# Transformer block: gated branches, top-k attention, and routed mixture of experts

A Trainium2 kernel in Tile, and a series of changes to it. Each change is traced through the code, then its result is given.

The kernel computes three gated branches (a gated MLP, gated linear attention and top-k softmax attention), then an output projection, a router and expert MLPs with an overflow path. A Python job list issues the projections in chunks: each chunk calls `need` for its weight units, advances the `Weave` by one tick and then prefetches, and generators such as `gla`, `attend` and `mod_rows` run at most one stage per tick. Large SBUF tiles share the tags `Y`, `YB`, `MG`, `T1`, `T2`, `T3` and `E` with one or two slots each, weights stream through three `raw` buffers, and matmul results use three `mm` and five `ms` banks. Most products are three float32r matmuls on high and low parts that ScalarE and VectorE or GpSimd split. Tile derives the semaphores from the tile accesses, and a slot passes to the next tile of its tag once every access of the old one has finished.

## The inputs

The reference program's inputs, by name, type and shape:

~~~text
x: float32 [1, 512, 1024]
c: float32 [1, 1024]
w_mod: float32 [1, 1024, 6144]
b_mod: float32 [1, 6144]
g_norm1: float32 [1, 1024]
g_norm2: float32 [1, 1024]
w_in: float32 [1, 1024, 7508]
gmlp_ln_g: float32 [1, 512]
gmlp_ln_b: float32 [1, 512]
gmlp_w_s: float32 [1, 4, 128, 128]
gmlp_b_s: float32 [1, 4, 128]
gla_w_gate2: float32 [1, 16, 256]
gla_b_gate: float32 [1, 256]
gla_norm_g: float32 [1, 128]
dsa_qnorm_g: float32 [1, 128]
dsa_knorm_g: float32 [1, 128]
rel_bias: float32 [32, 4]
w_branch: float32 [1, 3, 512, 1024]
b_branch_gate: float32 [1, 3, 1024]
w_out: float32 [1, 1024, 1024]
w_group: float32 [1, 1024, 4]
b_group: float32 [1, 4]
w_router: float32 [1, 1024, 16]
b_router: float32 [1, 16]
w_exp_gate: float32 [1, 16, 1024, 256]
w_exp_up: float32 [1, 16, 1024, 256]
w_exp_down: float32 [1, 16, 256, 1024]
~~~

## The kernel

This version passes the check below. Parts that the changes do not touch are left out, as marked.

~~~python
import math
from contextlib import ExitStack
from types import SimpleNamespace
import numpy as np
import concourse.bass as bass
import concourse.tile as tile
from concourse import mybir
from concourse.bass import ds
from concourse._compat import with_exitstack
FT = mybir.dt.float32
FR = mybir.dt.float32r
I32 = mybir.dt.int32
AF = mybir.ActivationFunctionType
OP = mybir.AluOpType
AX = mybir.AxisListType
PSUM = bass.MemoryType.PSUM
DRAM = bass.MemoryType.DRAM
S = 512
D = 1024
NT = 4
EPS = 1e-6
TOPK = 128
NEG = -1e30
OFF = -3e38
TILES_T = (["sp", "iq0", "iq1"] + [f"gq{i}" for i in range(2)] + [f"gk{i}" for i in range(2)]
           + [f"au{i}" for i in range(4)] + [f"ga{i}" for i in range(24)])
COLS = {"au": 0, "av": 512, "gq": 1024, "gk": 1280, "gv": 1536, "gr": 2048, "lr": 2560, "dq": 2576,
        "dk": 3088, "dv": 3600, "iq": 4112, "ik": 4368, "iw": 4432, "ga": 4436}
TOK = [n + str(i) for n in ("gv", "gr", "av", "dq", "dk", "dv") for i in range(2)]
C_IOTA, C_TOK, C_KC, C_KT, C_KE, C_KO, C_LST = 0, 128, 132, 181, 229, 278, 327
C_END = 455
LV = [1, 2, 4, 8, 16, 32, 64]
def constants():
# ... lines 34 to 67 left out
    oh = (np.arange(32)[:, None] == bucket[::-1][None, :]).astype(np.float32)
    return np.eye(128, dtype=np.float32), c, neg, oh, tl
def lay_out(a):
    f = {k: np.ascontiguousarray(v) for k, v in a.items()}
# ... lines 72 to 113 left out
    o["w_ed"] = f["w_exp_down"][0]
    return o
PV_G1, PV_SH, PV_SC, PV_BG, PV_Q, PV_K, PV_C, PV_G2 = 0, 8, 16, 24, 48, 49, 50, 58
def bcast(ap, n, off=0, p=128):
    return bass.AP(tensor=ap.tensor, offset=ap.offset + off, ap=[[0, p], [1, n]])
class Weave:
    def __init__(self):
        self.q, self.t, self.n = [], 0, 0
    def start(self, gen, delay=0):
        self.q.append((self.t + delay, self.n, gen))
        self.n += 1
    def tick(self):
        due = sorted(e for e in self.q if e[0] <= self.t)
        self.q = [e for e in self.q if e[0] > self.t]
        for _, n, g in due:
            d = next(g, None)
            if d is not None:
                self.q.append((self.t + d, n, g))
        self.t += 1
    def drain(self):
        while self.q:
            self.tick()
@with_exitstack
def trunk(ctx: ExitStack, tc: tile.TileContext, I, out, dbg=None):
    nc = tc.nc
    dbg = dbg or {}
    def dump(name, ap):
        if name in dbg:
            nc.sync.dma_start(dbg[name], ap)
    V, A, G, T, SY = nc.vector, nc.scalar, nc.gpsimd, nc.tensor, nc.sync
    consts = ctx.enter_context(tc.tile_pool(name="consts", bufs=1))
    dram = ctx.enter_context(tc.tile_pool(name="dram", bufs=1, space=DRAM))
    pmm = ctx.enter_context(tc.tile_pool(name="pmm", bufs=3, space=PSUM))
    pms = ctx.enter_context(tc.tile_pool(name="pms", bufs=5, space=PSUM))
    sm = ctx.enter_context(tc.tile_pool(name="sm", bufs=2))
    ph1 = ExitStack()
    def pool(name, st=ph1, bufs=1, side="left"):
        return st.enter_context(tc.tile_pool(name=name, bufs=bufs, side=side, reuse_waits="tile"))
    bt_ = pool("bt_", ctx)
    bp = pool("bp")
    sp_ = pool("sp_", bufs=9)
    wps = ExitStack()
    mp = pool("mp", wps)
    ws = pool("ws", wps, bufs=4)
    hps = ExitStack()
    c1 = pool("c1", hps)
    hp = pool("hp", hps, side="right")
    ctx.enter_context(tc.manual_schedule())
    BUFS = {"Y": 2, "YB": 2, "MG": 2, "T1": 1, "T2": 1, "T3": 1, "E": 2}
    def bank(name="ms"):
        return (pmm if name == "mm" else pms).tile([128, 512], FT, name="bank_" + name)
    def sml(name="s"):
        return sp_.tile([128, 512], FT, name=name, tag="s")
    def big(tag, name, dt=FT, n=2048):
        return {"Y": mp, "YB": mp, "T1": bp, "T2": bp}.get(tag, bt_).tile([128, n], dt, name=name, tag=tag, bufs=BUFS[tag])
    def pair(tag, name):
        return [big(tag, name + x, FR).rearrange("p (k t) -> p k t", k=4) for x in "hl"]
    def mm3(o, l, r, first, last):
        for i, (a, b) in enumerate(((0, 0), (0, 1), (1, 0))):
            T.matmul(o, l[a], r[b], start=first and i == 0, stop=last and i == 2)
    def rsqrt(dst, src, scale, n):
        t = sm.tile([128, n], FT, name="rs_t", tag="rs_t", bufs=3)
        V.tensor_scalar(t, src, scale, EPS, OP.mult, OP.add)
        G.tensor_tensor(dst, t, mhalf[:, 0:n], OP.pow)
    def split(hi, lo, src, eng=None, scale=None):
        if scale is None:
            A.activation(hi, src, AF.Copy)
            (eng or V).tensor_tensor(lo, src, hi.bitcast(FT), OP.subtract)
        else:
            A.activation(hi, src, AF.Copy, scale=scale)
            V.scalar_tensor_tensor(lo, src, scale, hi.bitcast(FT), OP.mult, OP.subtract)
    ident = consts.tile([128, 128], FT, name="ident")
    pv = consts.tile([128, 66], FT, name="pv")
    A.dma_start(pv, I["pv"])
    A.dma_start(ident, I["id"])
    mhalf = consts.tile([128, 16], FT, name="mhalf")
    ones_c = consts.tile([128, 128], FT, name="ones_c")
    G.memset(mhalf, -0.5)
    G.memset(ones_c, 1.0)
    xt_ = [big("T3", "xa"), big("E", "xb")]
    xts = [xt_[ti // 2][:, (ti % 2) * 1024:(ti % 2) * 1024 + 1024] for ti in range(NT)]
    for ti in range(NT):
        SY.dma_start(xts[ti], I["x"][ti * 128:(ti + 1) * 128])
    wmr, first_raw = [], {}
    def load_mod(dc):
        t = big(("Y", "YB")[dc % 2], "wmod").rearrange("p (k h c) -> p k h c", k=8, h=2)
        a = I["w_mod"]
        for h in range(2):
            SY.dma_start(t[:, :, h, :], bass.AP(tensor=a.tensor, offset=a.offset + dc * 128 + 1024 * h,
                                                ap=[[8 * 6144, 128], [6144, 8], [1, 128]]))
        wmr.append(t)
    def load_unit(src, k):
        raw = ws.tile([128, 1024], FT, name="raw", bufs=3)
        SY.dma_start(raw.rearrange("p (k c) -> p k c", k=k), src)
        return raw
    def split_unit(raw, k, hl=None, eng=None):
        hi, lo = hl or (ws.tile([128, 1024], FR, name="whi"), ws.tile([128, 1024], FR, name="wlo"))
        split(hi, lo, raw, eng)
        return [t.rearrange("p (k c) -> p k c", k=k) for t in (hi, lo)]
    def first_load(i):
        first_raw[i] = load_unit(I["w_t"][i].rearrange("p (k c) -> p k c", k=8), 8)
    mgt = [big("MG", f"mg_{i}", FR) for i in range(2)]
    fu = {}
    def first_split(i):
        hl = None if i < 4 else [mgt[j][:, (i - 4) * 1024:(i - 3) * 1024] for j in range(2)]
        fu[i] = split_unit(first_raw[i], 8, hl, G)
# ... lines 220 to 223 left out
    th = sm.tile([128, 8], FT, name="c_th")
    A.activation(th, pv[:, PV_C:PV_C + 8], AF.Tanh, scale=0.5)
    c_act = consts.tile([128, 8], FT, name="c_act")
    V.scalar_tensor_tensor(th, th, 1.0, pv[:, PV_C:PV_C + 8], OP.add, OP.mult)
    V.tensor_scalar(c_act, th, 0.5, None, OP.mult)
    bsc = consts.tile([128, 8], FT, name="bsc")
    V.tensor_scalar(bsc, pv[:, PV_SC:PV_SC + 8], 1.0, None, OP.add)
    bgh = consts.tile([128, 24], FT, name="bgh")
    V.tensor_scalar(bgh, pv[:, PV_BG:PV_BG + 24], 0.5, None, OP.mult)
    gqk = consts.tile([128, 1], FT, name="gqk")
    V.tensor_tensor(gqk, pv[:, PV_Q:PV_Q + 1], pv[:, PV_K:PV_K + 1], OP.mult)
    hT = [hp.tile([128, 8, 512], FR, name="hTh"), hp.tile([128, 8, 512], FR, name="hTl")]
    xnT = [big("T1", "xnT0").rearrange("p (k t) -> p k t", k=4), big("T2", "xnT1").rearrange("p (k t) -> p k t", k=4)]
    ss = sm.tile([128, 4], FT, name="ss", bufs=1)
    rstd = sm.tile([128, 4], FT, name="rstd1", bufs=1)
    for ti in range(NT):
        scr = big("E", "scr", n=1024)
        A.activation(scr, xts[ti], AF.Square, accum_out=ss[:, ti:ti + 1])
        rsqrt(rstd[:, ti:ti + 1], ss[:, ti:ti + 1], 1.0 / D, 1)
        V.tensor_scalar(xts[ti], xts[ti], rstd[:, ti:ti + 1], None, OP.mult)
    def x_t(dc):
        b = bank()
        for ti in range(NT):
            T.transpose(b[:, ti * 128:(ti + 1) * 128], xts[ti][:, dc * 128:(dc + 1) * 128], ident)
        def evac():
            if dc % 2 or dc > 3:
                A.activation(xnT[dc // 4][:, dc % 4], b, AF.Copy)
            else:
                V.tensor_copy(xnT[dc // 4][:, dc % 4], b)
        return evac
    mods_ = {}
    def mod_gemv(dc):
# ... lines 256 to 267 left out
    def mod_apply(dc):
        md = mods_.pop(dc)
        mc = sm.tile([128, 2], FT, name="mc", bufs=3)
        V.tensor_scalar(mc[:, 0:1], md[:, 0:1], pv[:, PV_SH + dc:PV_SH + dc + 1], None, OP.add)
        V.tensor_scalar(mc[:, 1:2], md[:, 1:2], bsc[:, dc:dc + 1], pv[:, PV_G1 + dc:PV_G1 + dc + 1], OP.add, OP.mult)
        hf = sml("hf")
        A.activation(hf, xnT[dc // 4][:, dc % 4], AF.Identity, bias=mc[:, 0:1], scale=mc[:, 1:2])
        split(hT[0][:, dc], hT[1][:, dc], hf)
    sb = {}
    def first_mm(i, dc):
        if i not in sb:
            sb[i] = bank("mm" if i < 3 else "ms")
        mm3(sb[i], [x[:, dc] for x in fu[i]], [x[:, dc] for x in hT], dc == 0, dc == 7)
    def first_c(dc):
        n = min(2 * (dc + 1), 6)
        for i in range(n):
            for d in (range(dc + 1) if i >= n - 2 and dc < 3 else (dc,)):
                first_mm(i, d)
    loads = [(load_mod, 2), (first_load, 2), (first_load, 3), (load_mod, 3), (first_load, 4), (first_load, 5), (load_mod, 4),
             (load_mod, 5), (load_mod, 6), (load_mod, 7)]
    for dc in range(9):
# ... lines 289 to 294 left out
        if dc < 8:
            mod_gemv(dc)
        ev = [x_t(i) for i in {1: (3, 4), 2: (5,), 3: (6,), 4: (7,)}.get(dc, ())]
        if dc == 0:
            first_split(0)
# ... lines 300 to 308 left out
    TLr = c1.tile([128, 1280], FR, name="TLr")
    tl0 = big("E", "tl0")
    SY.dma_start(tl0, I["tl"])
    mk = c1.tile([128, 768], mybir.dt.uint8, name="mk")
    masks = [mk[:, 128 * i:128 * (i + 1)] for i in range(6)]
    neg0 = c1.tile([128, 128], FT, name="neg0")
# ... lines 315 to 319 left out
    gnb = c1.tile([128, 128], FT, name="gnb")
    SY.dma_start(gnb, bcast(I["gnorm"], 128))
    t5 = sml("t5")
    relt = sm.tile([32, 4], FT, name="relt", bufs=1)
    SY.dma_start(t5[0:32, :], I["t5"])
    SY.dma_start(relt, I["rel"])
    u_d = dram.tile([4, 640], FT, name="u_d")
    m_d = dram.tile([128, 4, 640], FT, name="m_d")
    mod_d = dram.tile([2, 1024], FT, name="mod_d")
    wv = Weave()
    R = SimpleNamespace()
    sc_t = [None]
    bg = []
    def fill(n):
        for _ in range(min(n, len(bg))):
            bg.pop(0)()
# ... lines 336 to 338 left out
    def add_units(lst):
        i0 = len(units)
        units.extend(lst)
        return list(range(i0, len(units)))
    def prefetch(upto_split, upto_load, maxs=1):
        while pos_["load"] < min(upto_load, len(units)) and pos_["load"] < pos_["split"] + 3:
            u = pos_["load"]
            uraw[u] = load_unit(*units[u][1:3])
            pos_["load"] += 1
        n = 0
        while pos_["split"] < min(upto_split, pos_["load"]) and n < maxs:
            u = pos_["split"]
            kind, src, k = units[u][:3]
# ... lines 352 to 357 left out
    def need(us):
        while us and pos_["split"] <= us[-1]:
            prefetch(us[-1] + 1, us[-1] + 3)
    rounds_per_tick = [1]
    def chunk(us, fn):
        need(us)
        wv.tick()
        fn()
        n, u = 0, us[-1] + 1
        while u < len(units) and n < 2:
            n += units[u][0] == "w"
            u += 1
        prefetch(u, u + 3)
        fill(rounds_per_tick[0])
    def job_t(name, evac):
        us = add_units([("w", I["w_t"][TILES_T.index(name)].rearrange("p (k c) -> p k c", k=8), 8)])
        def run():
            b = bank("mm")
            for hf in range(2):
                def go(hf=hf):
                    g = usplit[us[0]]
                    for kt in range(4 * hf, 4 * hf + 4):
                        mm3(b, [x[:, kt] for x in g], [x[:, kt] for x in hT], kt == 0, kt == 7)
                chunk(us, go)
            evac(b)
        jobs.append(run)
    def job_m(name, evac):
        i = 2 * TOK.index(name)
        us = add_units([("w", I["w_m"][i + q].rearrange("p (k c) -> p k c", k=4), 4) for q in range(2)])
        def run():
            for j in range(2):
                b = bank("mm")
                for t in range(2):
                    def go(t=t):
                        g = [usplit[u] for u in us]
                        ti = 2 * j + t
                        for kt in range(8):
                            mm3(b[:, t * 256:t * 256 + 256], [x[:, kt, ti * 128:(ti + 1) * 128] for x in hT],
                                [x[:, kt % 4] for x in g[kt // 4]], kt == 0, kt == 7)
                    chunk(us, go)
                evac(b.rearrange("p (t c) -> p t c", t=2), j)
        jobs.append(run)
    def job_a(hf, kt, q, fn):
        a = I["w_mod"]
        src = bass.AP(tensor=a.tensor, offset=a.offset + kt * 6144 + 2048 + 2048 * hf + 1024 * q, ap=[[8 * 6144, 128], [1, 1024]])
        add_units([(fn, src.rearrange("p (k c) -> p k c", k=1), 1)])
    def job_f(fn):
        jobs.append(fn)
    def go_all():
        while jobs:
            jobs.pop(0)()
    def indexer():
# ... lines 410 to 424 left out
        yield 1
        wv.start(gate_decay(gaug))
        iwb = bank()
        for ti in range(NT):
            T.transpose(iwb[:, 4 * ti:4 * ti + 4], iwT[32:36, ti * 128:(ti + 1) * 128], ident[32:36, 32:36])
        iw = c1.tile([128, 16], FT, name="iw")
# ... lines 431 to 435 left out
        uz = sm.tile([4, 128], FT, name="uz", bufs=1)
# ... lines 437 to 442 left out
        for ti in (1, 2, 3):
            wd = 128 * (ti + 1)
            sc = c1.tile([128, wd], FT, name=f"sc{ti}")
# ... lines 446 to 462 left out
            def rnd(sc=sc, r=0):
                m8 = sm.tile([128, 8], FT, name="m8", bufs=4)
                V.max(m8, sc)
                V.match_replace(sc, m8, sc, -3e38)
                if r == TOPK // 8 - 1:
                    V.tensor_scalar(sc, sc, -3e38, NEG, OP.not_equal, OP.mult)
            for r in range(TOPK // 8):
                lst.append((r, ti, rnd))
        for r, _, f in sorted(lst, key=lambda a: (a[0], a[1])):
            bg.append(lambda f=f, r=r: f(r=r))
    gqk_t = big("T1", "gqkT").rearrange("p (a h t) -> p a h t", a=2, h=2)
    st = {}
    def gate_decay(gaug):
        ghl = big("E", "ghl", FR).rearrange("p (a t c) -> p a t c", a=2, t=4)
        st["ghl"] = ghl
        ms = []
# ... lines 479 to 496 left out
    def gla():
# ... lines 498 to 512 left out
        def scale_qk(E, lv, half):
            B = (LV + [128, 256])[lv]
            e5 = E.rearrange("p (n u b) -> p n u b", u=2, b=B)
            for u in range(2):
                src = gqk_t[:, 1 - u, half].rearrange("p (n u b) -> p n u b", u=2, b=B)
                (V if u else G).tensor_tensor(e5[:, :, u, :], e5[:, :, u, :], src[:, :, u, :], OP.mult)
        def decay(E, grp, hc, ti):
            b = bank()
            parts = [(0, 512, grp * 512)]
            if grp and ti % 2:
                parts = [(0, 384, 512), (384, 128, 1024)]
            for o, n, c0 in parts:
                for k in range(2):
                    T.matmul(b[:, o:o + n], ghl[:, k, ti, hc], TLr[:, c0:c0 + n], start=k == 0, stop=k == 1)
            A.activation(E[:, :, ti * 128:(ti + 1) * 128], b.rearrange("p (l t) -> p l t", l=4), AF.Exp)
        def finish(half, AD, AO1, AO2):
            yts = []
            for q in range(2):
# ... lines 531 to 541 left out
                oss = sm.tile([128, 4], FT, name="oss")
# ... lines 543 to 546 left out
                ors = sm.tile([128, 4], FT, name="ors")
# ... lines 548 to 562 left out
        for half in range(2):
            hc = slice(half * 128, half * 128 + 128)
            AD = [c1.tile([128, 512], FT, name=f"AD{q}") for q in range(2)]
            AO1 = [c1.tile([128, 512], FT, name=f"AO1{q}") for q in range(2)]
            AO2 = [c1.tile([128, 256], FT, name=f"AO2{q}") for q in range(2)]
            for q in range(2):
                G.memset(AD[q], 0.0)
            for grp in range(2):
                E = big("E", "E").rearrange("p (l t) -> p l t", l=4)
# ... lines 572 to 620 left out
        dump("ybl", yb[1].bitcast(FT))
        st["gla_done"] = True
    def gmlp_ln():
        av = st["av"]
# ... lines 625 to 635 left out
        for ti in range(NT):
            bs = sm.tile([128, 6], FT, name="bst")
            mv = sm.tile([128, 2], FT, name="bmv")
            V.bn_stats(bs, av[:, ti])
            V.bn_aggr(mv, bs)
            rv = sm.tile([128, 1], FT, name="lrs")
# ... lines 642 to 650 left out
    def gmlp_mix():
# ... lines 652 to 666 left out
        dump("yal", ya[1].bitcast(FT))
    wv.start(indexer())
    def ev_gk1(b):
        V.tensor_copy(gqk_t[:, 1, 1], b)
        dump("gqk", gqk_t)
    job_t("gk1", ev_gk1)
    def f():
        st["av"] = big("YB", "av").rearrange("p (t c) -> p t c", t=4)
        st["au"] = big("YB", "au").rearrange("p (t c) -> p t c", t=4)
        st["ya"] = pair("Y", "ya")
    job_f(f)
    for i in range(2):
        def ev(b, j, i=i):
            A.activation(st["av"][:, 2 * j:2 * j + 2, i * 256:(i + 1) * 256], b, AF.Copy)
        job_m(f"av{i}", ev)
    job_f(lambda: wv.start(gmlp_ln()))
    for g in range(4):
        def ev(b, g=g):
            A.activation(st["au"][:, g], b, AF.Copy)
        job_t(f"au{g}", ev)
    job_f(lambda: wv.start(gmlp_mix()))
    def f():
        st["gv"] = big("T2", "gv").rearrange("p (t c) -> p t c", t=4)
        st["sg"] = big("T3", "sg").rearrange("p (t c) -> p t c", t=4)
        st["yb"] = pair("YB", "yb")
        V.tensor_scalar(gnb, gnb, 0.5, None, OP.mult)
    for i in range(2):
        def ev(b, j, i=i):
            A.activation(st["gv"][:, 2 * j:2 * j + 2, i * 256:(i + 1) * 256], b, AF.Copy)
        if i == 0:
            job_f(f)
        job_m(f"gv{i}", ev)
    job_f(lambda: wv.start(gla(), 1))
    for i in range(2):
        def ev(b, j, i=i):
            t = sml("gth").rearrange("p (t c) -> p t c", t=2)
            A.activation(t, b, AF.Tanh, scale=0.5)
            V.scalar_tensor_tensor(t, t, 1.0, b, OP.add, OP.mult)
            for q in range(2):
                G.tensor_tensor(st["sg"][:, 2 * j:2 * j + 2, i * 256 + q * 128:i * 256 + q * 128 + 128],
                                t[:, :, q * 128:(q + 1) * 128], gnb[:, None, :].to_broadcast([128, 2, 128]), OP.mult)
        job_m(f"gr{i}", ev)
    def job_up(n, i):
        us = add_units([("w", I["w_branch"][n].rearrange("(k p) d -> p k d", p=128)[:, :, i * 256:i * 256 + 256], 4)])
        def run():
            y = st["y" + "abc"[n]]
            for q in range(2):
                dt = 2 * i + q
                b = bank("mm")
                def go():
                    g = usplit[us[0]]
                    c = slice(q * 128, q * 128 + 128)
                    for k in range(4):
                        mm3(b, [x[:, k, c] for x in g], [x[:, k] for x in y], k == 0, k == 3)
                chunk(us, go)
                m = st["mg"][dt // 4][:, dt % 4]
                t = st["gate", n, dt]
                if n == 0:
                    V.scalar_tensor_tensor(m, t, 1.0, b, OP.add, OP.mult)
                else:
                    u = sml("ut")
                    V.scalar_tensor_tensor(u, t, 1.0, b, OP.add, OP.mult)
                    if n == 1:
                        G.tensor_tensor(m, m, u, OP.add)
                    else:
                        V.tensor_tensor(u, m, u, OP.add)
                        split(st["mgs"][0][dt // 4][:, dt % 4], st["mgs"][1][dt // 4][:, dt % 4], u, scale=0.5)
        jobs.append(run)
    def branch(n):
        for i in range(4):
            for q in range(2):
                dt = 2 * i + q
                def ev(b, dt=dt):
                    t = sml("gate")
                    A.activation(t, b, AF.Tanh, scale=0.5, bias=bgh[:, 8 * n + dt:8 * n + dt + 1])
                    st["gate", n, dt] = t
                job_t(f"ga{8 * n + dt}", ev)
                if n == 2:
                    some_mods(2)
            job_up(n, i)
    def f():
        st["mg"] = [big("MG", "mg").rearrange("p (k t) -> p k t", k=4) for _ in range(2)]
    job_f(f)
    branch(0)
    def f():
        st["qT"] = big("Y", "qT").rearrange("p (h t) -> p h t", h=4)
        st["kT"] = big("Y", "kT").rearrange("p (h t) -> p h t", h=4)
    job_f(f)
    def qk_norm(qr, nm, i, j):
        dst = st["qT" if nm == "dq" else "kT"]
        sq = sml("sq")
        qr4 = qr.rearrange("p (a c) -> p a c", a=4)
        G.tensor_tensor(sq, qr, qr, OP.mult)
        s4 = sm.tile([128, 4], FT, name="qss")
        r4 = sm.tile([128, 4], FT, name="qrs")
        yield 1
        V.tensor_reduce(s4, sq.rearrange("p (a c) -> p a c", a=4), AX.X, OP.add)
        rsqrt(r4, s4, 1.0 / 128, 4)
        V.tensor_tensor(qr4, qr4, r4[:, :, None].to_broadcast([128, 4, 128]), OP.mult)
        yield 2
        pt = bank()
        for a in range(4):
            T.transpose(pt[:, a * 128:(a + 1) * 128], qr4[:, a], ident)
        o = dst[:, 2 * i:2 * i + 2, 256 * j:256 * j + 256].rearrange("p h (t x) -> p t h x", t=2)
        pi = pt.rearrange("p (t h x) -> p t h x", t=2, h=2)
        if nm == "dq":
            A.activation(o, pi, AF.Copy, scale=gqk)
        else:
            A.activation(o, pi, AF.Copy)
    def mod_unit(hf, kt, q):
        def fn(raw):
            if (kt, q) == (0, 0):
                st["acc", hf] = big("E", "acc")
            st["accn", hf] = st.get(("accn", hf), 0) + 1
            acc = st["acc", hf]
            c = slice(1024 * q, 1024 * q + 1024)
            if kt == 0:
                V.tensor_scalar(acc[:, c], raw, c_act[:, 0:1], None, OP.mult)
            else:
                V.scalar_tensor_tensor(acc[:, c], raw, c_act[:, kt:kt + 1], acc[:, c], OP.mult, OP.add)
        return fn
    def mod_rows(hf):
        while st.get(("accn", hf), 0) < 16:
            yield 1
        acc = st["acc", hf]
        o = st["mod", hf] = big("T3" if hf else "E", "modb")
        for j in range(4):
            s = slice(j * 512, (j + 1) * 512)
            bm = sml("bm")
            A.dma_start(bm, bcast(I["b_mod"], 512, off=2048 * (hf + 1) + j * 512))
            g2 = None
            if hf and j < 2:
                g2 = sml("g2")
                A.dma_start(g2, bcast(I["g_norm2"], 512, off=512 * j))
            b = bank()
            T.matmul(b, ones_c, acc[:, s], start=True, stop=True)
            yield 1
            if g2 is None:
                V.tensor_tensor(o[:, s], b, bm, OP.add)
            else:
                V.tensor_tensor(bm, b, bm, OP.add)
                V.scalar_tensor_tensor(o[:, s], bm, 1.0, g2, OP.add, OP.mult)
            if hf == (j < 2):
                A.dma_start(mod_d[1 - hf:2 - hf, 512 * (j % 2):512 * (j % 2) + 512], (o if g2 is None else bm)[0:1, s if g2 is None else slice(0, 512)])
            yield 1
    def router_consts():
# ... lines 813 to 816 left out
        V.tensor_copy(R.ones, ones_c)
        V.tensor_copy(R.lst, lst)
        V.tensor_copy(R.tok, R.cst[:, C_TOK:C_TOK + 4, None].to_broadcast([128, 4, 4]))
        V.scalar_tensor_tensor(R.mcol[:, 0], R.mcol[:, 0], 1.0, pv[:, PV_G2:PV_G2 + 8], OP.add, OP.mult)
        t = sml("shw")[:, 0:216].rearrange("p (k n) -> p k n", k=8)
        V.tensor_tensor(t, R.wrs, R.mcol[:, 1, :, None].to_broadcast([128, 8, 27]), OP.mult)
        V.tensor_tensor(R.wrs, R.wrs, R.mcol[:, 0, :, None].to_broadcast([128, 8, 27]), OP.mult)
        t2 = sml("shr")
        V.tensor_reduce(t2[:, 0:27], t.rearrange("p k n -> p n k"), AX.X, OP.add)
        yield 1
        b = bank()
        T.matmul(b[:, 0:27], ones_c, t2[:, 0:27], start=True, stop=True)
        yield 1
        V.tensor_tensor(R.brb, R.brb, b[:, 0:27], OP.add)
    mods = [(hf, kt, q) for hf in (1, 0) for kt in range(8) for q in range(2)]
    def some_mods(n):
        for _ in range(min(n, len(mods))):
            m = mods.pop(0)
            job_a(*m, mod_unit(*m))
    for nm in ("dq", "dk"):
        for i in range(2):
            def ev(b, j, i=i, nm=nm):
                qr = sml("qr")
                A.activation(qr, b.rearrange("p t c -> p (t c)"), AF.Copy)
                wv.start(qk_norm(qr, nm, i, j), 1)
            job_m(f"{nm}{i}", ev)
            if (nm, i) == ("dk", 0):
                def f():
                    while not st.get("gla_done"):
                        wv.tick()
                    st["dv"] = big("T3", "dv").rearrange("p (t c) -> p t c", t=4)
                job_f(f)
            if (nm, i) == ("dk", 1):
                some_mods(3)
    for i in range(2):
        def ev(b, j, i=i):
            A.activation(st["dv"][:, 2 * j:2 * j + 2, i * 256:(i + 1) * 256], b, AF.Copy)
        job_m(f"dv{i}", ev)
        some_mods(4)
    def attend(h, ti):
        wd = 128 * (ti + 1)
        qT, kT, dv = st["qT"], st["kT"], st["dv"]
        if ti == 0:
            bt = sml("bt")
            SY.dma_start(bt, bass.AP(tensor=m_d.tensor, offset=m_d.offset + h * 640 + 127, ap=[[4 * 640 - 1, 128], [1, 512]]))
            st["bt", h] = bt
            st["yc_b", h] = bank()
            yield 1
        bt = st["bt", h]
        b = bank()
        T.matmul(b[:, 0:wd], qT[:, h, ti * 128:(ti + 1) * 128], kT[:, h, 0:wd], start=True, stop=True)
        L = sml("L")
        V.scalar_tensor_tensor(L[:, 0:wd], b[:, 0:wd], 128 ** -0.5, bt[:, 384 - 128 * ti:512], OP.mult, OP.add)
        mx, nm, z, rz = [sm.tile([128, 1], FT, name=n, bufs=3) for n in ("mx", "nmx", "z", "rz")]
        ng = neg0 if ti == 0 else sc_t[ti]
        V.tensor_tensor_reduce(L[:, 0:wd], L[:, 0:wd], ng, 1.0, -3e38, OP.add, OP.max, mx)
        V.tensor_scalar(nm, mx, -1.0, None, OP.mult)
        A.activation(L[:, 0:wd], L[:, 0:wd], AF.Exp, bias=nm, accum_out=z)
        V.reciprocal(rz, z)
        V.tensor_scalar(L[:, 0:wd], L[:, 0:wd], rz, None, OP.mult)
        yield 2
        pt = bank()
        for si in range(ti + 1):
            T.transpose(pt[:, si * 128:(si + 1) * 128], L[:, si * 128:(si + 1) * 128], ident)
        pT = sml("pT")
        A.activation(pT[:, 0:wd], pt[:, 0:wd], AF.Copy)
        yield 1
        yb_ = st["yc_b", h]
        for si in range(ti + 1):
            T.matmul(yb_[:, ti * 128:(ti + 1) * 128], dv[:, si, h * 128:(h + 1) * 128],
                     pT[:, si * 128:(si + 1) * 128], start=si == 0, stop=si == ti)
        if ti == 3:
            yc = st["yc"]
            split(yc[0][:, h], yc[1][:, h], yb_)
            if h == 3:
                st["att_done"] = True
                dump("ych", yc[0].bitcast(FT))
                dump("ycl", yc[1].bitcast(FT))
    def f():
        fill(len(bg))
        st["yc"] = [big(t, "yc", FR).rearrange("p (k t) -> p k t", k=4) for t in ("T1", "T2")]
        n = 0
        for h in range(4):
            for ti in range(NT):
                wv.start(attend(h, ti), n + (2 if ti == 0 else 3))
                n += 1
    job_f(f)
    for i in range(4):
        for q in range(2):
            dt = 2 * i + q
            def ev(b, dt=dt):
                t = sml("gate")
                A.activation(t, b, AF.Tanh, scale=0.5, bias=bgh[:, 8 + dt:8 + dt + 1])
                st["gate", 1, dt] = t
            job_t(f"ga{8 + dt}", ev)
            some_mods(1)
        job_up(1, i)
        some_mods(1)
    RAWS = ["E"] + ["X"] * 4 + ["MG", "MG", "T1", "T2"]
    order = list(range(16)) + ["x"]
    raws = {}
    ex_v = []
    def expert_src(e, i):
        nm, k = (("w_eg", 8), ("w_eu", 8), ("w_ed", 2))[i]
        src = I[nm][e] if isinstance(e, int) else I[nm][ds(e, 1)].rearrange("e k f -> (e k) f")
        return src.rearrange("(p k) f -> p (k f)", k=k)
    def load_raw(j):
        if j >= 51:
            return
        e = order[j // 3]
        if e == "x":
            if not ex_v:
                ex_v.append(nc.sync.value_load(R.ex_i[0:1, 0:1], min_val=0, max_val=15))
            e = ex_v[0]
        n = len(RAWS)
        if j < n:
            raws[j] = R.rawx.tile([128, 2048], FT, name="raw_x") if RAWS[j] == "X" else big(RAWS[j], "raw_e")
        else:
            raws[j] = raws[j - n]
        SY.dma_start(raws[j], expert_src(e, j % 3))
    def load_x():
        st["x1"] = [big(t, "x1").rearrange("p (t c) -> p t c", t=2) for t in ("T1", "T2")]
        for j in range(2):
            SY.dma_start(st["x1"][j], I["x"][256 * j:256 * j + 256].rearrange("(t p) d -> p t d", p=128))
    def f():
        while not st.get("att_done"):
            wv.tick()
        st["mgs"] = [[big(t, "mgs", FR).rearrange("p (k t) -> p k t", k=4) for t in r] for r in (("Y", "Y"), ("YB", "YB"))]
        wv.start(mod_rows(1), 1)
        wv.start(mod_rows(0), 9)
    some_mods(2)
    job_f(f)
    branch(2)
    def f():
        for i in range(2):
            dump(f"mg{i}", st["mg"][i])
        hps.close()
        rp = pool("rp", ctx, side="right")
        R.sm2 = pool("sm2", ctx, 2, side="right")
        for n, shp, dt in (("cst", [C_LST], FT), ("wrs", [8, 27], FT), ("brb", [27], FT), ("ex_i", [1], I32), ("ssp", [4, 4], FT),
                           ("rs2", [4], FT), ("LG", [4, 27], FT), ("EL", [4, 22], FT), ("MT", [2, 4, 8], FT), ("comb", [4, 16], FT),
                           ("mem", [4, 16], FR), ("ones", [128], FR), ("lst", [128], FR), ("tok", [4, 4], FR), ("e16", [4, 16], FT), ("e4", [4, 4], FT), ("z", [2, 4], FT), ("nmem", [4, 16], FT), ("mcol", [2, 8], FT), ("pos", [4, 16], FT),
                           ("tw", [16, 4, 4], FR), ("twx", [4, 4], FR), ("posx", [4], FT), ("key", [49], FT), ("pa", [4, 16], FT),
                           ("cnt", [16], FT), ("nov_i", [1], I32), ("nover", [1], FT)):
            setattr(R, n, rp.tile([128] + shp, dt, name=n))
        G.memset(R.EL, OFF)
        G.memset(R.MT, OFF)
        A.dma_start(R.wrs, I["wr"].rearrange("(k p) n -> p k n", p=128))
        A.dma_start(R.brb, bcast(I["br"], 27))
        A.dma_start(R.cst, I["cst"][:, 0:C_LST])
        wv.start(router_consts(), 1)
        R.rawx = pool("rawx", ctx, bufs=4, side="right")
        load_raw(0)
        load_raw(1)
    jobs.insert(len(jobs) - 1, f)
    h2_d = dram.tile([512, 1024], FT, name="h2_d")
    X1 = lambda t: st["x1"][t // 2][:, t % 2]
    xT, part = {}, [0] * 4
    def out_evac(t, c0, n, b):
        c = slice(c0, c0 + n)
        u = sml("mx1")[:, 0:n]
        V.tensor_tensor(u, b, st["mod", 0][:, c], OP.mult)
        V.tensor_tensor(X1(t)[:, c], X1(t)[:, c], u, OP.add)
        sq = sml("sq2")[:, 0:n]
        A.activation(sq, X1(t)[:, c], AF.Square, scale=1.0 / 32, accum_out=R.ssp[:, t, part[t]:part[t] + 1])
        part[t] += 1
# ... lines 983 to 993 left out
    def logits(t, ks, last=7, b=None):
        b = b or bank()
        for k in ks:
            T.matmul(b[:, 0:27], xT.pop((t, k)), R.wrs[:, k], start=k in (0, 4), stop=k in (3, 7))
        if 3 in ks:
            V.tensor_copy(R.LG[:, t], b[:, 0:27])
        elif 7 in ks:
            V.tensor_tensor(R.LG[:, t], R.LG[:, t], b[:, 0:27], OP.add)
        return b
    def norm_pre(t):
        for i in range(1, 3):
            V.tensor_tensor(R.ssp[:, t, 0:1], R.ssp[:, t, 0:1], R.ssp[:, t, i:i + 1], OP.add)
    def norm2(t):
        s = R.sm2.tile([128, 1], FT, name="ms2")
        V.scalar_tensor_tensor(s, R.ssp[:, t, 3:4], EPS, R.ssp[:, t, 0:1], OP.add, OP.add)
        G.tensor_tensor(R.rs2[:, t:t + 1], s, mhalf[:, 0:1], OP.pow)
    def norm_lg(t):
        V.scalar_tensor_tensor(R.LG[:, t], R.LG[:, t], R.rs2[:, t:t + 1], R.brb, OP.mult, OP.add)
    def h2_rows(t, hf, eng=None):
        s = slice(hf * 512, hf * 512 + 512)
        s2 = slice(1024 + hf * 512, 1024 + hf * 512 + 512)
        h2 = sml("h2")
        if eng is None:
# ... lines 1017 to 1022 left out
    def out_rows(t):
        SY.dma_start(out[t * 128:(t + 1) * 128], X1(t))
    def route(t):
        lg, el, m1, m2 = R.LG[:, t], R.EL[:, t], R.MT[:, 0, t], R.MT[:, 1, t]
        V.tensor_reduce(m1[:, 0:1], lg[:, 0:4], AX.X, OP.max)
        r = R.sm2.tile([128, 11], FT, name="rt_g")
        V.match_replace(r, m1, lg[:, 0:11], -OFF)
        ng = R.sm2.tile([128, 4], FT, name="rt_n")
# ... lines 1031 to 1033 left out
        m8 = R.sm2.tile([128, 8], FT, name="rt_8")
        V.max(m8, el[:, 0:16])
        V.tensor_copy(m2[:, 0:2], m8[:, 0:2])
        r2 = R.sm2.tile([128, 22], FT, name="rt_r")
# ... lines 1038 to 1052 left out
    def tile_chain(t):
        x1_t(t, 512, 512)
        norm_pre(t)
        norm2(t)
        yield 1
        logits(t, range(4, 8))
        norm_lg(t)
        h2_rows(t, 0)
        h2_rows(t, 1)
        out_rows(t)
        route(t)
# ... lines 1064 to 1069 left out
    def out_mm(t, g, kts):
        if (t, g) not in ob:
            ob[t, g] = bank("mm")
        for kt in kts:
            mm3(ob[t, g][:, 0:256], [m[kt // 4][:, kt % 4, t * 128:(t + 1) * 128] for m in st["mgs"]],
                [x[:, kt % 4] for x in usplit[us_o[2 * g + kt // 4]]], kt == 0, kt == 7)
    def half_t(t):
        x1_t(t, 0, 512)
        yield 1
        logits(t, range(4))
    def f():
        load_x()
        k7 = range(7)
        seq = [(t, g) for g in range(2) for t in range(4)] + [(0, 2), (1, 2), (0, 3), (1, 3), (2, 2), (2, 3), (3, 2), (3, 3)]
        for t, g in seq:
            parts = {(0, 0): [(0, k7)], (1, 0): [(1, k7), (0, (7,)), (1, (7,))]}.get((t, g), [(t, range(8))])
            def go():
                for t_, kts in parts:
                    out_mm(t_, g, kts)
            chunk(us_o[:2 * g + 2], go)
            for t_ in {(0, 0): (), (1, 0): (0, 1)}.get((t, g), (t,)):
                if (t_, g) == (3, 3):
                    norm_pre(3)
                out_evac(t_, 256 * g, 256, ob[t_, g][:, 0:256])
            if g == 1:
                wv.start(half_t(t), 1)
            elif g == 3 and t < 3:
                wv.start(tile_chain(t), 1)
            for j in {(3, 1): (2,), (0, 2): (3,), (1, 2): (4,), (0, 3): (5,), (1, 3): (6,), (3, 2): (7,)}.get((t, g), ()):
                load_raw(j)
    job_f(f)
    go_all()
    wv.drain()
    wps.close()
    es = ExitStack()
    gp = pool("gp", es, bufs=3)
    ep = pool("ep", es, bufs=2)
    wfull = {}
    def w_units(e):
# ... lines 1109 to 1111 left out
        def gu_unit(q, i, eng):
            if i == 0:
                gu.append([gp.tile([128, 4, 512], FR, name="gu" + x) for x in "hl"])
            k, c = slice(4 * q, 4 * q + 4), slice(i * 256, i * 256 + 256)
            split(gu[q][0][:, :, c], gu[q][1][:, :, c], r[i][:, k], eng)
        def dn_unit(q, eng):
            dn.append([ep.tile([128, 1024], FR, name=f"dn{x}{q}", bufs=1) for x in "hl"])
            split(dn[q][0], dn[q][1], r[2][:, q], eng)
        nx = lambda i: load_raw(3 * e + i + len(RAWS))
        return [lambda: gu_unit(0, 0, V), lambda: gu_unit(0, 1, G), lambda: (gu_unit(1, 0, V), nx(0)), lambda: (gu_unit(1, 1, G), nx(1)),
                lambda: dn_unit(0, V), lambda: (dn_unit(1, V), nx(2))]
    posT = R.pos.rearrange("p t e -> p e t")
    oh_, X_, wsl_, idx_, XT_, act_, aT_ = {}, {}, {}, {}, {}, {}, {}
    def one_hot(e, po=None):
        if po is None:
            po = R.posx if order[e] == "x" else posT[:, order[e]]
        oh = sp_.tile([128, 512], FR, name="oh", tag="s").rearrange("p (t j) -> p t j", t=4)
        V.tensor_tensor(oh, R.cst[:, None, C_IOTA:C_IOTA + 128].to_broadcast([128, 4, 128]),
                        po[:, :, None].to_broadcast([128, 4, 128]), OP.is_equal)
        oh_[e] = oh
    def slot_rows(e, b=None):
        if b is None:
            b = bank()
            for ti in range(NT):
                T.matmul(b[:, 0:4], oh_[e][:, ti], R.tok[:, ti], start=ti == 0, stop=ti == 3)
        idx = R.sm2.tile([128, 1], I32, name="idx", bufs=6)
        V.tensor_copy(idx, b[:, 0:1])
        X = st["mod", 1][:, 0:1024] if e % 3 == 2 else ep.tile([128, 1024], FT, name="X")
        G.indirect_dma_start(X, None, h2_d, bass.IndirectOffsetOnAxis(idx[:, 0:1], 0))
        X_[e], idx_[e] = X, idx
    def slot_w(e):
# ... lines 1143 to 1146 left out
        wsl = R.sm2.tile([128, 2], FT, name="wsl", bufs=6)
        V.tensor_copy(wsl, b[:, 1:3])
        V.tensor_tensor(wsl[:, 0:1], wsl[:, 0:1], wsl[:, 1:2], OP.add)
        wsl_[e] = wsl
        return b
    def slots(e):
        slot_rows(e, slot_w(e))
    def x_rows(e):
        X = X_.pop(e)
        XT = [ep.tile([128, 8, 128], FR, name="XT" + x) for x in "hl"]
        for hf in range(2):
            b = bank()
            for k in range(4):
                T.transpose(b[:, k * 128:(k + 1) * 128], X[:, 4 * hf + k::8], ident)
            s = slice(4 * hf, 4 * hf + 4)
            split(XT[0][:, s], XT[1][:, s], b.rearrange("p (k t) -> p k t", k=4))
        XT_[e] = XT
    gb = {}
    def gate_up(e, kts):
        if e not in gb:
            gb[e] = bank("mm")
        for kt in kts:
            mm3(gb[e], [x[:, kt] for x in XT_[e]], [x[:, kt % 4] for x in wfull[e][0][kt // 4]], kt == 0, kt == 7)
    def activate(e):
        b, act = gb.pop(e), sml("act")
        A.activation(act[:, 0:256], b[:, 0:256], AF.Silu)
        V.tensor_tensor(act[:, 0:256], act[:, 0:256], b[:, 256:512], OP.mult)
        act_[e] = act
    def act_t(e):
        b, act = bank(), act_.pop(e)
        for k in range(2):
            T.transpose(b[:, k * 128:(k + 1) * 128], act[:, k:256:2], ident)
        aT = [sp_.tile([128, 512], FR, name="aT", tag="s")[:, 0:256].rearrange("p (k t) -> p k t", k=2) for _ in range(2)]
        split(aT[0], aT[1], b[:, 0:256].rearrange("p (k t) -> p k t", k=2))
        aT_[e] = aT
# ... lines 1182 to 1219 left out
    UN = [w_units(0)]
# ... lines 1221 to 1235 left out
    def choose(tiles):
        t = lambda n, k: tiles.tile([128, k], FT, name=n)
# ... lines 1238 to 1250 left out
        m64 = tiles.tile([128, 4, 16], FT, name="km64")
# ... lines 1252 to 1262 left out
    def overflow():
        V.memset(R.key, 1.0)
        V.tensor_tensor(R.key[:, 0:48].rearrange("p (e c) -> p e c", c=3), R.cnt[:, :, None].to_broadcast([128, 16, 3]),
                        R.cst[:, C_KT:C_KT + 48].rearrange("p (e c) -> p e c", c=3), OP.is_gt)
        V.tensor_reduce(R.nover, R.key[:, 0:48], AX.X, OP.add)
        V.tensor_scalar(R.nov_i, R.nover, -1.0, 0.0, OP.add, OP.max)
        V.tensor_tensor(R.key, R.key, R.cst[:, C_KC:C_KC + 49], OP.mult)
        choose(R.sm2)
# ... lines 1271 to 1278 left out
    NE = len(order)
    for e in range(NE + 1):
        none = [lambda: None] * 6
        UN.append(w_units(e + 1) if e + 1 < NE else none)
        U = UN[e + 1][:4] + UN[e][4:]
# ... lines 1284 to 1313 left out
    def expert(rv):
        raw = []
        for i in range(3):
            raw.append(lp.tile([128, 2048], FT, name=f"raw{i}"))
            SY.dma_start(raw[i], expert_src(rv, i))
        oh = lp.tile([128, 4, 128], FR, name="oh")
# ... lines 1320 to 1324 left out
        idx = lp.tile([128, 1], I32, name="idx")
        V.tensor_copy(idx, b[:, 0:1])
        wsl = lp.tile([128, 2], FT, name="wsl")
        V.tensor_copy(wsl, b[:, 1:3])
        V.tensor_tensor(wsl[:, 0:1], wsl[:, 0:1], wsl[:, 1:2], OP.add)
        X = lp.tile([128, 1024], FT, name="X")
        G.indirect_dma_start(X, None, h2_d, bass.IndirectOffsetOnAxis(idx[:, 0:1], 0))
        gu = [lp.tile([128, 8, 512], FR, name="gu" + x) for x in "hl"]
        dn = [lp.tile([128, 2, 1024], FR, name="dn" + x) for x in "hl"]
        XT = [lp.tile([128, 8, 128], FR, name="XT" + x) for x in "hl"]
# ... lines 1335 to 1347 left out
        act = lp.tile([128, 256], FT, name="act")
# ... lines 1349 to 1353 left out
        aT = [lp.tile([128, 2, 128], FR, name="aT" + x) for x in "hl"]
        split(aT[0], aT[1], b[:, 0:256].rearrange("p (k t) -> p k t", k=2))
        y = lp.tile([128, 1024], FT, name="y")
# ... lines 1357 to 1367 left out
def kernel(**inputs):
# ... lines 1369 to 1372 left out
    I = {k[3:-5]: nc.dram_tensor(k, v.shape, mybir.dt.from_np(v.dtype), kind="ExternalInput").ap() for k, v in arrays.items()}
    out = nc.dram_tensor("out_0_dram", (S, D), FT, kind="ExternalOutput").ap()
# ... lines 1375 to 1379 left out
~~~

## The check

Each version is built for the chip and then run in the instruction-level simulator with its race detector on. The run must end, and the outputs must be finite and agree with the reference within bounds. A version can fail by a data race (a PSUM bank conflict among them), a semaphore race, a deadlock, NaN or inf, wrong values, a read of memory that it has not written, or a refusal by the build. The simulator fills memory that was never written with NaN and refuses most reads of bytes that still belong to an earlier tile. Tile gives a tile its slot at its first write; tiles of one tag take their slots in the order in which the code first writes them, while other ready work may be reordered; a deadlock over slots is found when the kernel is built.

## Change 1, to the kernel above

~~~diff
--- before.py
+++ after.py
@@ -852,7 +852,7 @@
         def ev(b, j, i=i):
             A.activation(st["dv"][:, 2 * j:2 * j + 2, i * 256:(i + 1) * 256], b, AF.Copy)
         job_m(f"dv{i}", ev)
-        some_mods(4)
+        some_mods(3)
     def attend(h, ti):
         wd = 128 * (ti + 1)
         qT, kT, dv = st["qT"], st["kT"], st["dv"]
@@ -894,7 +894,7 @@
                 dump("ycl", yc[1].bitcast(FT))
     def f():
         fill(len(bg))
-        st["yc"] = [big(t, "yc", FR).rearrange("p (k t) -> p k t", k=4) for t in ("T1", "T2")]
+        st["yc"] = pair("Y", "yc")
         n = 0
         for h in range(4):
             for ti in range(NT):
~~~

The change stores `yc` in the two `Y` slots through `pair("Y", "yc")` instead of in `T1` and `T2`, and queues three rather than four mod units after each `dv` job. Two things are to be checked: whether both `Y` slots, last given to `qT` and `kT`, can be free at the first write of `yc` in `attend`, and whether `mod_rows` still reads each `acc` only after its sixteen updates.

`qT` and `kT` hold both `Y` slots, and every `attend` reads them in its logits matmul. With n = 4h + ti, the logits come n + 3 ticks after the job, the transposes and the `pT` copy at n + 5, and the `yb_` matmul at n + 6. Head 0 reaches `split(yc[0][:, h], yc[1][:, h], yb_)` at tick 9, with the logits of n = 6 to 15 still to come.

That first ScalarE write needs a `Y` slot, and 0 of 2 are free. The body runs under `tc.manual_schedule()`; the Trainium skill (TensorE: Matmul & The Clock Gate) states that ScalarE's queue is strict FIFO and matmuls start in program order. Behind the write stands the `pT` copy of n = 4. The `yb_` matmul of n = 4 needs that copy, and behind it on TensorE stand the logits of n = 7 to 15. Those must finish before `qT` and `kT` are released.

The `acc` reads are ordered: 3 + 6 + 12 + 2 = 23 units precede `mod_rows`, `branch(2)` queues the other 9, and the `accn` loop yields until 16. The slot circle alone stops the build.

Verdict: it deadlocks.

Result: the version deadlocked.

~~~text
DeadlockException: Deadlock detected!
Tile ych_3594 (needed by I-3879, InstActivation from kernel.py::180) is waiting for a slot of tag 'Y' of pool 'mp' (bufs=2); all of that tag's slots are held by kT_2620, qT_2619.
If the tiles on a line above must be live at the same time, raise bufs= for their tag or give some of them another tag.
  line 1375, in kernel: with tile.TileContext(nc) as tc:
~~~

## Change 2, to the kernel above

~~~diff
--- before.py
+++ after.py
@@ -165,7 +165,7 @@
     def sml(name="s"):
         return sp_.tile([128, 512], FT, name=name, tag="s")
     def big(tag, name, dt=FT, n=2048):
-        return {"Y": mp, "YB": mp, "T1": bp, "T2": bp}.get(tag, bt_).tile([128, n], dt, name=name, tag=tag, bufs=BUFS[tag])
+        return {"Y": bp, "YB": mp, "T1": mp, "T2": mp}.get(tag, bt_).tile([128, n], dt, name=name, tag=tag, bufs=BUFS[tag])
     def pair(tag, name):
         return [big(tag, name + x, FR).rearrange("p (k t) -> p k t", k=4) for x in "hl"]
     def mm3(o, l, r, first, last):
@@ -741,16 +741,17 @@
                     A.activation(t, b, AF.Tanh, scale=0.5, bias=bgh[:, 8 * n + dt:8 * n + dt + 1])
                     st["gate", n, dt] = t
                 job_t(f"ga{8 * n + dt}", ev)
-                if n == 2:
-                    some_mods(2)
             job_up(n, i)
     def f():
         st["mg"] = [big("MG", "mg").rearrange("p (k t) -> p k t", k=4) for _ in range(2)]
     job_f(f)
     branch(0)
     def f():
-        st["qT"] = big("Y", "qT").rearrange("p (h t) -> p h t", h=4)
-        st["kT"] = big("Y", "kT").rearrange("p (h t) -> p h t", h=4)
+        while not st.get("gla_done"):
+            wv.tick()
+        st["qT"] = big("T1", "qT").rearrange("p (h t) -> p h t", h=4)
+        st["kT"] = big("T2", "kT").rearrange("p (h t) -> p h t", h=4)
+        st["dv"] = big("T3", "dv").rearrange("p (t c) -> p t c", t=4)
     job_f(f)
     def qk_norm(qr, nm, i, j):
         dst = st["qT" if nm == "dq" else "kT"]
@@ -763,7 +764,7 @@
         V.tensor_reduce(s4, sq.rearrange("p (a c) -> p a c", a=4), AX.X, OP.add)
         rsqrt(r4, s4, 1.0 / 128, 4)
         V.tensor_tensor(qr4, qr4, r4[:, :, None].to_broadcast([128, 4, 128]), OP.mult)
-        yield 2
+        yield 1
         pt = bank()
         for a in range(4):
             T.transpose(pt[:, a * 128:(a + 1) * 128], qr4[:, a], ident)
@@ -777,7 +778,6 @@
         def fn(raw):
             if (kt, q) == (0, 0):
                 st["acc", hf] = big("E", "acc")
-            st["accn", hf] = st.get(("accn", hf), 0) + 1
             acc = st["acc", hf]
             c = slice(1024 * q, 1024 * q + 1024)
             if kt == 0:
@@ -786,8 +786,6 @@
                 V.scalar_tensor_tensor(acc[:, c], raw, c_act[:, kt:kt + 1], acc[:, c], OP.mult, OP.add)
         return fn
     def mod_rows(hf):
-        while st.get(("accn", hf), 0) < 16:
-            yield 1
         acc = st["acc", hf]
         o = st["mod", hf] = big("T3" if hf else "E", "modb")
         for j in range(4):
@@ -823,7 +821,6 @@
         V.tensor_tensor(R.wrs, R.wrs, R.mcol[:, 0, :, None].to_broadcast([128, 8, 27]), OP.mult)
         t2 = sml("shr")
         V.tensor_reduce(t2[:, 0:27], t.rearrange("p k n -> p n k"), AX.X, OP.add)
-        yield 1
         b = bank()
         T.matmul(b[:, 0:27], ones_c, t2[:, 0:27], start=True, stop=True)
         yield 1
@@ -840,19 +837,12 @@
                 A.activation(qr, b.rearrange("p t c -> p (t c)"), AF.Copy)
                 wv.start(qk_norm(qr, nm, i, j), 1)
             job_m(f"{nm}{i}", ev)
-            if (nm, i) == ("dk", 0):
-                def f():
-                    while not st.get("gla_done"):
-                        wv.tick()
-                    st["dv"] = big("T3", "dv").rearrange("p (t c) -> p t c", t=4)
-                job_f(f)
-            if (nm, i) == ("dk", 1):
-                some_mods(3)
+            some_mods(3)
     for i in range(2):
         def ev(b, j, i=i):
             A.activation(st["dv"][:, 2 * j:2 * j + 2, i * 256:(i + 1) * 256], b, AF.Copy)
         job_m(f"dv{i}", ev)
-        some_mods(4)
+        some_mods(3)
     def attend(h, ti):
         wd = 128 * (ti + 1)
         qT, kT, dv = st["qT"], st["kT"], st["dv"]
@@ -894,7 +884,7 @@
                 dump("ycl", yc[1].bitcast(FT))
     def f():
         fill(len(bg))
-        st["yc"] = [big(t, "yc", FR).rearrange("p (k t) -> p k t", k=4) for t in ("T1", "T2")]
+        st["yc"] = pair("Y", "yc")
         n = 0
         for h in range(4):
             for ti in range(NT):
@@ -912,7 +902,7 @@
             some_mods(1)
         job_up(1, i)
         some_mods(1)
-    RAWS = ["E"] + ["X"] * 4 + ["MG", "MG", "T1", "T2"]
+    RAWS = ["E"] + ["X"] * 4 + ["MG", "MG", "Y", "Y"]
     order = list(range(16)) + ["x"]
     raws = {}
     ex_v = []
@@ -935,16 +925,16 @@
             raws[j] = raws[j - n]
         SY.dma_start(raws[j], expert_src(e, j % 3))
     def load_x():
-        st["x1"] = [big(t, "x1").rearrange("p (t c) -> p t c", t=2) for t in ("T1", "T2")]
+        st["x1"] = [big("Y", "x1").rearrange("p (t c) -> p t c", t=2) for _ in range(2)]
         for j in range(2):
             SY.dma_start(st["x1"][j], I["x"][256 * j:256 * j + 256].rearrange("(t p) d -> p t d", p=128))
     def f():
         while not st.get("att_done"):
             wv.tick()
-        st["mgs"] = [[big(t, "mgs", FR).rearrange("p (k t) -> p k t", k=4) for t in r] for r in (("Y", "Y"), ("YB", "YB"))]
+        st["mgs"] = [[big(t, "mgs", FR).rearrange("p (k t) -> p k t", k=4) for t in r] for r in (("T1", "T2"), ("YB", "YB"))]
         wv.start(mod_rows(1), 1)
         wv.start(mod_rows(0), 9)
-    some_mods(2)
+    some_mods(99)
     job_f(f)
     branch(2)
     def f():
~~~

The change swaps the pools and uses of `Y` and `T1`/`T2`, moves the `gla_done` wait ahead of `qT` and `kT`, queues all mod units before `branch(2)`, drops the `accn` wait and one yield, and shortens another. Two things are to be checked: whether every single-slot or two-slot tag is free of readers at its next tile's first write, and whether all `acc` updates are issued before `mod_rows` reads them.

`Y` passes from `ya` to `yc` to `x1`. `ya` is last read by `job_up(0, i)` in `branch(0)`, ahead of every `attend`; `yc` is last read by `job_up(2, i)`, ahead of `load_x`. `load_raw(7)` follows chunk (3, 2), whose tick has issued `out_rows(1)`, the end of `x1[0]`. `T1` and `T2` pass from `gqk_t` and `gv` to `qT` and `kT` after the `gla_done` loop, then to `mgs[0]` after the `att_done` loop. `T3` passes from `sg` to `dv` to `modb` behind the same loops. The first `acc` takes its `E` slot behind the two weight units of `dq0`, after `gla`. Two `Y` slots trade pools with one `T1` and one `T2`, all 8 KiB per partition, so both pools keep their size.

The units number 4 × 3 + 2 × 3 + 12 = 30, and `some_mods(99)` adds the last 2. All 32 have indices below that of `ga16`. The first chunk of `branch(2)` calls `need`, which loops until `pos_["split"]` passes `us[-1]`, before `wv.tick()`; `mod_rows(1)` is due one tick later still. The dropped and the shortened yield change only ticks: each reader still follows its writer in the code, and Tile tracks that dependence.

Verdict: it passes the check.

Result: the version passed the check.

## Change 3, on top of change 2

~~~diff
--- before.py
+++ after.py
@@ -842,7 +842,7 @@
         def ev(b, j, i=i):
             A.activation(st["dv"][:, 2 * j:2 * j + 2, i * 256:(i + 1) * 256], b, AF.Copy)
         job_m(f"dv{i}", ev)
-        some_mods(3)
+        some_mods(4)
     def attend(h, ti):
         wd = 128 * (ti + 1)
         qT, kT, dv = st["qT"], st["kT"], st["dv"]
@@ -884,7 +884,7 @@
                 dump("ycl", yc[1].bitcast(FT))
     def f():
         fill(len(bg))
-        st["yc"] = pair("Y", "yc")
+        st["yc"] = [big(t, "yc", FR).rearrange("p (k t) -> p k t", k=4) for t in ("T1", "T2")]
         n = 0
         for h in range(4):
             for ti in range(NT):
~~~

The change stores `yc` in `T1` and `T2` instead of in the two `Y` slots, and queues four rather than three mod units after each `dv` job. Two things are to be checked: whether all thirty-two mod units are issued before `mod_rows` reads `acc`, and whether the slots of `qT` in `T1` and `kT` in `T2` can be free when `attend` first writes `yc`.

The units number 12 after the `dq` and `dk` jobs, 8 after the `dv` jobs and 12 in the branch-one loop, so 32 are queued and `some_mods(99)` finds none left. All have indices below that of `ga16`, whose first chunk calls `need` before its tick, so `acc` is complete before `mod_rows` reads it.

`T1` and `T2` have one slot each, held by `qT` and `kT`. Every `attend` reads both in its logits matmul, at tick n + 3 for n = 4h + ti. Head 0 first writes `yc[0]` at tick 9, through the ScalarE copy in `split`, and the logits of n = 6 to 15 are issued after it.

That copy waits for `T1`. Under `tc.manual_schedule()` it stands on ScalarE ahead of the `pT` copy of n = 4, and the Trainium skill (TensorE: Matmul & The Clock Gate) calls that queue strict FIFO. The `yb_` matmul of n = 4 lacks its `pT`, and matmuls start in program order, so the logits of n = 7 to 15 stay behind it. They are the reads that must finish before `qT` gives up the one `T1` slot, and the circle is closed.

Verdict: it deadlocks.

Result: the version deadlocked.

~~~text
DeadlockException: Deadlock detected!
Tile yc_3628 (needed by I-3913, InstActivation from kernel.py::180) is waiting for a slot of tag 'T1' of pool 'mp' (bufs=1); all of that tag's slots are held by qT_2760.
If the tiles on a line above must be live at the same time, raise bufs= for their tag or give some of them another tag.
  line 1365, in kernel: with tile.TileContext(nc) as tc:
~~~

## Change 4, to the kernel above

~~~diff
--- before.py
+++ after.py
@@ -741,8 +741,6 @@
                     A.activation(t, b, AF.Tanh, scale=0.5, bias=bgh[:, 8 * n + dt:8 * n + dt + 1])
                     st["gate", n, dt] = t
                 job_t(f"ga{8 * n + dt}", ev)
-                if n == 2:
-                    some_mods(2)
             job_up(n, i)
     def f():
         st["mg"] = [big("MG", "mg").rearrange("p (k t) -> p k t", k=4) for _ in range(2)]
@@ -777,7 +775,6 @@
         def fn(raw):
             if (kt, q) == (0, 0):
                 st["acc", hf] = big("E", "acc")
-            st["accn", hf] = st.get(("accn", hf), 0) + 1
             acc = st["acc", hf]
             c = slice(1024 * q, 1024 * q + 1024)
             if kt == 0:
@@ -786,8 +783,6 @@
                 V.scalar_tensor_tensor(acc[:, c], raw, c_act[:, kt:kt + 1], acc[:, c], OP.mult, OP.add)
         return fn
     def mod_rows(hf):
-        while st.get(("accn", hf), 0) < 16:
-            yield 1
         acc = st["acc", hf]
         o = st["mod", hf] = big("T3" if hf else "E", "modb")
         for j in range(4):
@@ -847,7 +842,7 @@
                     st["dv"] = big("T3", "dv").rearrange("p (t c) -> p t c", t=4)
                 job_f(f)
             if (nm, i) == ("dk", 1):
-                some_mods(3)
+                some_mods(4)
     for i in range(2):
         def ev(b, j, i=i):
             A.activation(st["dv"][:, 2 * j:2 * j + 2, i * 256:(i + 1) * 256], b, AF.Copy)
@@ -909,7 +904,7 @@
                 A.activation(t, b, AF.Tanh, scale=0.5, bias=bgh[:, 8 + dt:8 + dt + 1])
                 st["gate", 1, dt] = t
             job_t(f"ga{8 + dt}", ev)
-            some_mods(1)
+            some_mods(2)
         job_up(1, i)
         some_mods(1)
     RAWS = ["E"] + ["X"] * 4 + ["MG", "MG", "T1", "T2"]
@@ -944,7 +939,7 @@
         st["mgs"] = [[big(t, "mgs", FR).rearrange("p (k t) -> p k t", k=4) for t in r] for r in (("Y", "Y"), ("YB", "YB"))]
         wv.start(mod_rows(1), 1)
         wv.start(mod_rows(0), 9)
-    some_mods(2)
+    some_mods(99)
     job_f(f)
     branch(2)
     def f():
~~~

The change removes the `accn` counter and the wait on it in `mod_rows`, and queues every mod unit before `branch(2)` rather than partly inside it. Two things are to be checked: whether the units still pending when the job starts `mod_rows` are all issued before its first matmul on `acc`, and whether `acc` takes an `E` slot only after `gla` has issued its last use of that tag.

The units number 4 after `dk1`, 8 after the two `dv` jobs and 8 × 2 + 4 = 20 in the branch-one loop: 32 in all, so `some_mods(99)` adds none. Every unit has an index below that of `ga16`. The job starts `mod_rows(1)` with delay 1 and `mod_rows(0)` with delay 9. The next chunk is the first of `ga16`; it runs `need(us)` before `wv.tick()`, and `need` loops until `pos_["split"]` has passed `us[-1]`. Whatever is pending is issued there, one chunk before the tick that first runs `mod_rows(1)`.

The first unit stands behind the two weight units of `dk1`. After a `dk0` chunk the lookahead stops once it has counted two `"w"` units, which are exactly those of `dk1`, so `prefetch` splits no mod unit there. Between `dk0` and `dk1` the job list spins until `gla_done`, which `gla` sets at its end. The first `acc` is therefore written after the last use of `E` in `gla`. The first `E` tile after the two `acc` tiles, `modb` of `mod_rows(0)`, is written at tick 10, after the last matmul on the first `acc` at tick 7.

Verdict: it passes the check.

Result: the version passed the check.

## Change 5, to the kernel above

~~~diff
--- before.py
+++ after.py
@@ -786,8 +786,6 @@
                 V.scalar_tensor_tensor(acc[:, c], raw, c_act[:, kt:kt + 1], acc[:, c], OP.mult, OP.add)
         return fn
     def mod_rows(hf):
-        while st.get(("accn", hf), 0) < 16:
-            yield 1
         acc = st["acc", hf]
         o = st["mod", hf] = big("T3" if hf else "E", "modb")
         for j in range(4):
@@ -823,7 +821,6 @@
         V.tensor_tensor(R.wrs, R.wrs, R.mcol[:, 0, :, None].to_broadcast([128, 8, 27]), OP.mult)
         t2 = sml("shr")
         V.tensor_reduce(t2[:, 0:27], t.rearrange("p k n -> p n k"), AX.X, OP.add)
-        yield 1
         b = bank()
         T.matmul(b[:, 0:27], ones_c, t2[:, 0:27], start=True, stop=True)
         yield 1
~~~

The change removes the `accn` wait at the head of `mod_rows` and one yield before the matmul in `router_consts`, leaving the mod units spread into `branch(2)`. Two things are to be checked: whether the `acc` columns each matmul of `mod_rows(0)` reads have had all eight `kt` updates issued by that tick, and whether the `router_consts` matmul still follows the reduction that fills `t2`.

Before the job that starts `mod_rows`, 3 + 8 + 12 + 2 = 25 units are queued, all 16 of `hf` 1 among them. The other 7 follow `ga16`, `ga17` and `ga18` in twos and `ga19` alone; the last three are (`kt` 6, `q` 1), (`kt` 7, `q` 0) and (`kt` 7, `q` 1). Every `job_t` and `job_up` spends two ticks, so from tick 0 `ga16` has 0 and 1, `ga17` 2 and 3, the first `job_up` 4 and 5, `ga18` 6 and 7, `ga19` 8 and 9, and the second `job_up` 10 and 11.

`mod_rows(0)` issues its matmuls at ticks 9, 11, 13 and 15. The first two read columns 0 to 1023, the `q` 0 half; the `need` call of `ga19`, before tick 8, has issued (`kt` 7, `q` 0). The last two read the `q` 1 half; the `need` call of the second `job_up`, before tick 10, has issued (`kt` 7, `q` 1). `mod_rows(1)` starts at tick 1, with its 16 units issued before tick 0.

In `router_consts`, `V.tensor_reduce` into `t2` still precedes the matmul that reads `t2[:, 0:27]`. Tile orders the two by that read after write, whichever tick issues them.

Verdict: it passes the check.

Result: the version passed the check.

## Change 6, on top of change 4

~~~diff
--- before.py
+++ after.py
@@ -847,7 +847,7 @@
         def ev(b, j, i=i):
             A.activation(st["dv"][:, 2 * j:2 * j + 2, i * 256:(i + 1) * 256], b, AF.Copy)
         job_m(f"dv{i}", ev)
-        some_mods(4)
+        some_mods(3)
     def attend(h, ti):
         wd = 128 * (ti + 1)
         qT, kT, dv = st["qT"], st["kT"], st["dv"]
@@ -904,7 +904,7 @@
                 A.activation(t, b, AF.Tanh, scale=0.5, bias=bgh[:, 8 + dt:8 + dt + 1])
                 st["gate", 1, dt] = t
             job_t(f"ga{8 + dt}", ev)
-            some_mods(2)
+            some_mods(1)
         job_up(1, i)
         some_mods(1)
     RAWS = ["E"] + ["X"] * 4 + ["MG", "MG", "T1", "T2"]
~~~

The change queues three rather than four mod units after each `dv` job and one rather than two after each branch-one gate job, leaving the rest to `some_mods(99)`. Two things are to be checked: whether the units left to `some_mods(99)` are all issued before `mod_rows`, which has no wait, reads `acc`, and whether that longer run of units can cycle through the three `raw` buffers.

The units number 4 after `dk1`, 6 after the `dv` jobs and 8 + 4 = 12 in the branch-one loop, 22 in all, so `some_mods(99)` queues 10: `hf` 0, `kt` 3 to 7, both halves. They stand directly before the weight unit of `ga16`. The first chunk of `ga16` runs `need(us)`, which repeats `prefetch` until `pos_["split"]` has passed `us[-1]`, and only then `wv.tick()`. `mod_rows(1)` was started with delay 1 and `mod_rows(0)` with delay 9, so neither runs in that tick, and every update precedes their reads in the code.

`prefetch` loads a unit only while `pos_["load"] < pos_["split"] + 3`. With `bufs=3`, the load that needs the buffer of unit u is written after the update of unit u. That update is one VectorE instruction; it needs its own `raw` and the preceding update of `acc`. The second `acc` starts at unit 16, six units before this run, so its `E` slot is already assigned. No update waits for a later load, and the 10 units pass through the three buffers in order.

Verdict: it passes the check.

Result: the version passed the check.

## Change 7, on top of change 6

~~~diff
--- before.py
+++ after.py
@@ -847,7 +847,7 @@
         def ev(b, j, i=i):
             A.activation(st["dv"][:, 2 * j:2 * j + 2, i * 256:(i + 1) * 256], b, AF.Copy)
         job_m(f"dv{i}", ev)
-        some_mods(3)
+        some_mods(4)
     def attend(h, ti):
         wd = 128 * (ti + 1)
         qT, kT, dv = st["qT"], st["kT"], st["dv"]
~~~

The change queues four rather than three mod units after each `dv` job, so that `some_mods(99)` takes two fewer. Two things are to be checked: whether the `need` call of the first `branch(2)` chunk issues every remaining mod unit before a tick runs `mod_rows`, and whether both `acc` tiles can hold their `E` slots from their first writes, the second of which is now earlier, until `mod_rows` has read them.

The units number 4 after `dk1`, 8 after the `dv` jobs and 12 in the branch-one loop, 24 in all, and `some_mods(99)` takes the last 8: `hf` 0, `kt` 4 to 7. They precede the weight unit of `ga16`. Its first chunk calls `need(us)` ahead of `wv.tick()`, and `need` ends only when `pos_["split"]` has passed `us[-1]`. `mod_rows(1)`, started with delay 1, is not due in that tick and runs in the second chunk.

`E` has two slots. The first `acc` starts with unit 0, behind `dk1` and so behind the `gla_done` loop. Unit 16, the start of the second `acc`, now follows `ga11` instead of `ga12`. From there both slots hold an `acc`, and `attend` and the branch-one jobs take no `E` tile.

The third tile, `modb` of `mod_rows(0)`, is first written at tick 10; the first `acc` has its last matmul at tick 7. The fourth comes from `load_raw(0)`, in the job inserted before `job_up(2, 3)`, after 8 × 2 + 3 × 2 = 22 ticks. The second `acc` is last read at tick 15, so each slot is passed on after its readers.

Verdict: it passes the check.

Result: the version passed the check.
